# A change to a kernel

A Trainium2 kernel in raw Bass. Each change is traced through the code before it is run; then its result is given, and at the end why.

## The inputs

From the reference program:

~~~python
D_MODEL = 1024
BATCH = 1
SEQ = 256
DEPTH = 2
N_MEM = 256
HEAD_DIM = 64
MIX_WIDTH = D_MODEL
MEM_HEADS = 4
MEM_WIDTH = MEM_HEADS * HEAD_DIM
MAIN_WIDTH = MIX_WIDTH - MEM_WIDTH
SB_HEADS = MAIN_WIDTH // HEAD_DIM
CONV_WIDTH = 3
D_FF = -(-8 * D_MODEL // (3 * 256)) * 256
N_A_LAYERS = DEPTH // 2
N_B_LAYERS = DEPTH - N_A_LAYERS
BLOCK_Q = 128
EPS = 1e-6
CHUNK = 64
N_META = 16
Q_BLOCK = 128
N_MIXERS = 3
NEG_INF = -1e30
REL_BUCKETS = 32
REL_MAX_DIST = 128
REL_HEADS = 16
D_FF_2 = 2816
A_HEADS = 8
A_HD = 64
A_VD = 2 * A_HD
B_HEADS = 16
B_Q_RANK = 256
B_KV_RANK = 256
B_VD = 64
IDX_HEADS = 8
IDX_DIM = 64
TOPK_MAX = 256
C_Q_HEADS = 16
C_KV_HEADS = 2
C_GROUP = C_Q_HEADS // C_KV_HEADS
C_HD = 64
WINDOW = 128
WINDOW_CHUNKS = -(-WINDOW // CHUNK)
C_BEHIND = WINDOW_CHUNKS * CHUNK
_drawn_inputs = setup_inputs
def setup_inputs(seed=0):
    out = dict(first_inputs(seed))
    for name, value in second_inputs(seed + 1).items():
        if name != "x":
            out[name + "_2"] = value
    return out
def setup_inputs(seed=0):
    import zlib
    import numpy as np
    out = dict(_drawn_inputs(seed))
    spreads = {}
    factors = {'kv_norm': 2.742, 'mem_norm': 5.979, 'b_q_norm_2': 8.0}
    for name, (base, spread) in spreads.items():
        noise = np.random.default_rng([zlib.crc32(name.encode()), seed]).standard_normal(out[name].shape)
        drawn = base * np.exp(spread * noise) if base else spread * noise
        out[name] = __import__('jax').numpy.asarray(drawn.astype(out[name].dtype))
    for name, factor in factors.items():
        out[name] = (out[name] * factor).astype(out[name].dtype)
    return out
~~~

## The kernel

This version passes the check below. Parts that the changes do not touch are left out, as marked.

~~~python
from contextlib import ExitStack
import numpy as np
import concourse.bass as bass
from concourse import mybir
F32 = mybir.dt.float32
F32R = mybir.dt.float32r
ACT = mybir.ActivationFunctionType
ALU = mybir.AluOpType
AX = mybir.AxisListType
P = 128
D = 1024
KT = D // P
SEQ = 256
META = 16
TOK = META + SEQ
REAL = slice(META, TOK)
ALL = slice(0, TOK)
F = 2816
FT = F // P
HD = 64
# ... lines 21 to 24 left out
HEADS = 16
# ... lines 26 to 28 left out
SLOT = 3 * KT * P
# ... lines 30 to 32 left out
COL_A, COL_B, COL_M = slice(0, KEYS_A), slice(KEYS_A, KEYS_A + TOK), slice(KEYS_A + TOK, KEYS_A + TOK + META)
LOG = KEYS_A + TOK + META
# ... lines 35 to 47 left out
        self.name, self.count, self.dmas, self.size, self.first = name, count, dmas, size, None
class Chunks:
    def __init__(self, stages):
        self.stages, self.at, self.landed = stages, [], []
        total = [0, 0]
        for st in stages:
# ... lines 54 to 73 left out
def two_blocks(nc, A, out):
    st, chunks = plan()
    ctx = ExitStack()
    def sb(name, shape, dt=F32, where=ctx):
        return where.enter_context(nc.sbuf_tensor(name, shape, dt))
    def sem(name):
        return ctx.enter_context(nc.semaphore(name))
    with ctx:
        x = sb("x", [P, KT, TOK])
        xg_hi, xg_lo = sb("xg_hi", [P, KT, TOK], F32R), sb("xg_lo", [P, KT, TOK], F32R)
        y_hi, y_lo = sb("y_hi", [P, KT, TOK], F32R), sb("y_lo", [P, KT, TOK], F32R)
        raw = [sb(f"raw{s}", [P, SLOT]) for s in range(2)]
        w_hi = [sb(f"w_hi{s}", [P, SLOT], F32R) for s in range(2)]
        w_lo = [sb(f"w_lo{s}", [P, SLOT], F32R) for s in range(2)]
        rstd, lnv, ssq, sq = sb("rstd", [P, TOK]), sb("lnv", [P, TOK]), sb("ssq", [P, TOK]), sb("sq", [P, 2, TOK])
        ident, ones, halves, tri = (sb(n, [P, P]) for n in ("ident", "ones", "halves", "tri"))
        eps, gains, small = sb("eps", [P, 1]), sb("gains", [P, P + KT]), sb("small", [P, 4])
# ... lines 91 to 93 left out
        with ExitStack() as one:
# ... lines 95 to 104 left out
            with ExitStack() as ph:
                qkv = sb("qkv", [P, 2, 3, SEQ], F32, ph)
                cu, cy = sb("cu", [P, 2, SEQ + 2], F32, ph), sb("cy", [P, 2, SEQ], F32, ph)
                vn, pm, ptm = sb("vn", [P, 2, P], F32, ph), sb("pm", [P, 4, MEM], F32, ph), sb("ptm", [P, 2, 2 * SEQ], F32, ph)
                nm1, sm1, rs1 = (sb(n, [P, 4], F32, ph) for n in ("nm1", "sm1", "rs1"))
                zm, sl, spl = (sb(n, [P, 2, 384], F32, ph) for n in ("zm", "sl", "spl"))
                causal = sb("causal", [P, 384], F32, ph)
                first_sq = sb("first_sq", [P, KT, SEQ], F32, ph)
                rbT, brow = sb("rbT", [HEADS, 32], F32, ph), sb("brow", [HEADS, SPAN], F32, ph)
        bias = sb("bias", [P, HEADS, LOG])
        with ExitStack() as ph:
            act2_hi, act2_lo = sb("act2_hi", [P, FT, TOK], F32R, ph), sb("act2_lo", [P, FT, TOK], F32R, ph)
# ... lines 117 to 123 stand in the diff
            osq, oln, oy = (sb(n, [P, TOK], F32, ph) for n in ("osq", "oln", "oy"))
        with ExitStack() as ph:
            kk = sb("kk", [P, 2, TOK], F32, ph)
            cq_hi, cq_lo = sb("cq_hi", [P, 2, SEQ], F32R, ph), sb("cq_lo", [P, 2, SEQ], F32R, ph)
            kid, wi, top = sb("kid", [P, TOK], F32, ph), sb("wi", [P, 2, 8], F32, ph), sb("top", [P, 2, 8], F32, ph)
            rel, score, vb = sb("rel", [P, 2, LOGB], F32, ph), sb("score", [P, LOGB], F32, ph), sb("vb", [P, 3, D], F32, ph)
            ckn, uv = sb("ckn", [P, 2, TOK], F32, ph), sb("uv", [P, 2, HEADS, HD], F32, ph)
            lq, rq = sb("lq", [P, 4], F32, ph), sb("rq", [P, 4], F32, ph)
            bpt0 = sb("bpt0", [P, 2, SEQ], F32, ph)
# ... lines 133 to 144 left out
        ot = bias[:, 0:5, :].rearrange("p h c -> p (h c)")[:, 0:2 * D].rearrange("p (t n) -> p t n", n=D)
        gated_sq, gated_ssq = gate1, up1[:, 0, :]
        meta_sq, meta_ssq = up1[:, 1, 0:KT * META], up1[:, 1, KT * META:KT * META + META]
        final_rstd, input_ssq = sq[:, 0, :], sq[:, 1, :]
        bank = ctx.enter_context(nc.psum_tensor("bank", [P, 8, 512], F32))
        scratch = nc.dram_tensor("bias_rows", [HEADS, SPAN], F32, kind="Internal").ap()
        skewed = nc.dram_tensor("bias_copies", [P, HEADS, SPAN], F32, kind="Internal").ap()
        landed = [sem(f"landed{s}") for s in range(2)]
# ... lines 153 to 159 stand in the diff
        mem_in = [sem(f"mem_in{half}") for half in range(2)]
        rb_in, rows_built, rows_stored, rows_copied = (sem(n) for n in ("rb_in", "rows_built", "rows_stored", "rows_copied"))
        uv_in, bias_cleared, bias_in, bias_ready = sem("uv_in"), sem("bias_cleared"), sem("bias_in"), sem("bias_ready")
        ident_ready, consts, causal_ready = sem("ident_ready"), sem("consts"), sem("causal_ready")
        vecs_turned, gains_ready, meta_turned = sem("vecs_turned"), sem("gains_ready"), sem("meta_turned")
        turned, meta_hi, input_ready = sem("turned"), sem("meta_hi"), sem("input_ready")
        lam_dots, lam_exp = sem("lam_dots"), sem("lam_exp")
        sq_ready, ssq_ready, xg_hi_ready, xg_ready = sem("sq_ready"), sem("ssq_ready"), sem("xg_hi_ready"), sem("xg_ready")
        stats_done, ln_done, rstd_ready = sem("stats_done"), sem("ln_done"), sem("rstd_ready")
        gate_ready, silu_ready = sem("gate_ready"), sem("silu_ready")
        act_full, act_hi_ready, act_ready = sem("act_full"), sem("act_hi_ready"), sem("act_ready")
        y_full, y_hi_ready, y_ready = sem("y_full"), sem("y_hi_ready"), sem("y_ready")
        v_turned, v_ready, o_done = sem("v_turned"), sem("v_ready"), sem("o_done")
        m_scores, m_max, m_exp, m_probs = sem("m_scores"), sem("m_max"), sem("m_exp"), sem("m_probs")
        m_turned, m_pt = sem("m_turned"), sem("m_pt")
        s_scores, s_masked, s_log, s_soft = sem("s_scores"), sem("s_masked"), sem("s_log"), sem("s_soft")
        s_tails, s_loga, s_probs = sem("s_tails"), sem("s_loga"), sem("s_probs")
        a_sq, a_sums, a_rms, a_qk, a_vt, a_v = (sem(n) for n in ("a_sq", "a_sums", "a_rms", "a_qk", "a_vt", "a_v"))
        a_logits, a_max, a_exp, a_pd, a_turned, a_pt = (sem(n) for n in ("a_logits", "a_max", "a_exp", "a_pd", "a_turned", "a_pt"))
        a_o, a_osq, a_osum, a_orms, a_oy = (sem(n) for n in ("a_o", "a_osq", "a_osum", "a_orms", "a_oy"))
        i_cqs, i_cq_sum, i_rcq, i_cq, i_cq_hi, i_cq_ready = (sem(n) for n in ("i_cqs", "i_cq_sum", "i_rcq", "i_cq", "i_cq_hi", "i_cq_ready"))
        i_sq, i_sums, i_rms, i_ckn = (sem(n) for n in ("i_sq", "i_sums", "i_rms", "i_ckn"))
        i_kid, i_kk, i_wt, i_w, i_dot, i_rel, i_score = (sem(n) for n in ("i_kid", "i_kk", "i_wt", "i_w", "i_dot", "i_rel", "i_score"))
        i_vb, i_vb_out, i_mask, i_masked = sem("i_vb"), sem("i_vb_out"), sem("i_mask"), sem("i_masked")
        b_sq, b_sums, b_rq, b_logits, b_max, b_exp = (sem(n) for n in ("b_sq", "b_sums", "b_rq", "b_logits", "b_max", "b_exp"))
        a_padded, b_padded = sem("a_padded"), sem("b_padded")
        b_p, b_turned, b_pt, b_o = (sem(n) for n in ("b_p", "b_turned", "b_pt", "b_o"))
        out_turned, out_a, out_v, stored = sem("out_turned"), sem("out_a"), sem("out_v"), sem("stored")
        v_step, a_step, g_step = sem("v_step"), sem("a_step"), sem("g_step")
        xg = (xg_hi, xg_lo)
# ... lines 190 to 197 left out
        def width(c):
            return c.stop - c.start
# ... lines 200 to 203 left out
        def column(t, d):
            return t[:, d:d + 1] if isinstance(d, int) else t[:, bass.ds(d, 1)]
        def across(ap, n):
            return ap.unsqueeze(1).broadcast_to([ap.shape[0], n, ap.shape[1]])
        def landed_at(stage, i, s):
            return chunks.landed[stage.first + s] + 16 * stage.dmas * i
        def place(g):
            stage, i = chunks.at[g]
            return stage, i // 2, i % 2
        def rows_of(w):
            return w.rearrange({1: "(t p) -> t p", 2: "l (t p) -> (l t) p"}[len(w.shape)], p=P)
# ... lines 215 to 220 stand in the diff
            return bank[:, {0: 3, 6: 6}.get(e, 7), 0:width(prep_cols[e])]
        class FeedForward:
            def __init__(self, n, cols, feeds, scale, hi, lo, gate, up, act_cols):
                self.n, self.cols, self.feeds, self.scale = n, cols, feeds, scale
                self.prep = feeds - 1
                self.hi, self.lo, self.gate, self.up, self.act_cols = hi, lo, gate, up, act_cols
                self.ups, self.downs = st[f"up{n}"], st[f"down{n}"]
                self.acts = FT * n
        one_mem = (act1_hi, act1_lo, gate1, up1, slice(0, SEQ))
        two_mem = (act2_hi, act2_lo, gate2, up2, ALL)
        last_mem = (act2_hi, act2_lo, gate2, up2, slice(0, SEQ))
# ... lines 232 to 235 left out
        outs = [(st["wo0"], 2, REAL, order_one), (st["wo1"], 4, REAL, order_one),
                (st["wo2"], 8, ALL, list(range(KT))), (st["wo3"], 11, REAL, list(range(KT)))]
        INDEX_BANKS, VALUE_BANKS = (5, 6, 7, 3), (2, 7)
        out_banks = [(0, 1, 2, 3, 0, 1, 2, 3), (0, 1, 2, 4, 0, 1, 2, 4), (0, 1, 2, 6, 7, 1, 2, 6), (0, 1, 3, 4, 0, 1, 3, 4)]
        SHARED = ((3, 8), range(3, MT + 4))
        AHEAD = slice(2 * KT * P, 3 * KT * P)
        EARLY = 6
        def queries(c):
            return raw[c % 2][:, 2 * KT * P:].rearrange("p (r q) -> p r q", q=SEQ)
        LAST = 2
        def output_piece(n):
            return slice(D - LAST * P, D) if n else slice(0, D - LAST * P)
        def turned_output(n, t):
            if n:
# ... lines 250 to 256 stand in the diff
        @block.sync
        def _(sp):
            def tiles(w, lo=0, hi=None):
                w = w if hi is None else w[:, lo:hi]
                return w.rearrange("(k p) (j n) -> p k j n", p=P, n=P)
            def pick(v, j):
                return v[:, :, j, :] if isinstance(j, int) else v[:, :, bass.ds(j, 1), :].rearrange("p k a n -> p k (a n)")
            def part(s, q, n=KT * P):
                return raw[s][:, q * n:(q + 1) * n].rearrange("p (k n) -> p k n", n=P)
            def free(stage, c):
                g = stage.first + c
                if not isinstance(g, int) or g >= 2:
                    sp.wait_ge(rest_ready, g - 1)
            def load(stage, c, s, *sources):
                slot = (stage.first + s) % 2
                free(stage, c)
                for q, src in enumerate(sources):
                    sp.dma_start(part(slot, q), src).then_inc(landed[slot], 16)
            def mixer(stage, *columns):
                for c in range(stage.count):
                    load(stage, c, c % 2, *(pick(v, j + c) for v, j in columns))
                    if stage is st["mem0"]:
                        (x_input if c == 0 else other_vectors)()
# ... lines 280 to 285 stand in the diff
                    with sp.Fori(first, last) as i:
                        for s in range(2):
                            load(f.ups, 2 * i + s, s, pick(gate, 2 * i + s), pick(up, 2 * i + s))
                        if also:
                            also(i)
                v = tiles(down)
                with sp.Fori(0, KT // 2) as i:
                    for s in range(2):
                        slot = (f.downs.first + s) % 2
                        free(f.downs, 2 * i + s)
                        sp.dma_start(raw[slot][:, 0:F].rearrange("p (k n) -> p k n", n=P),
                                     pick(v, 2 * i + s)).then_inc(landed[slot], 16)
            def x_input():
                sp.dma_start(xin[:, :, :], A["x"][0].rearrange("(t p) n -> p t n", p=P)).then_inc(x_in, 16)
            def other_vectors():
                for w, r in ((A["ffn_norm"], G_FFN), (A["final_norm"], G_FINAL), (A["ln_ffn1_2"], G_FFN1), (A["ln_mix_2"], G_LNMIX),
                             (A["ln_ffn2_2"], G_FFN2), (A["conv_w"][0], G_CONV), (A["b_latent_norm_2"][0], G_LATENT), (A["b_q_norm_2"][0], G_BQ)):
                    src = rows_of(w)
                    sp.dma_start(vecs[r:r + src.shape[0], :], src).then_inc(vec_in, 16)
                sp.dma_start(vecs2[0:1, :], A["a_subln_2"]).then_inc(vec_in, 16)
                for r in range(2):
                    for half in range(2):
                        sp.dma_start(vecs2[1 + r:2 + r, half * HD:(half + 1) * HD], A["a_qk_norm_2"][0, r:r + 1, :]).then_inc(vec_in, 16)
                sp.dma_start(metain[:, :], A["meta_tokens_2"]).then_inc(meta_in, 16)
                sp.dma_start(lamb[:, :, :], bass.AP(A["a_lambda_2"].tensor, A["a_lambda_2"].offset, [[0, P], [HD, 4], [1, HD]])).then_inc(vec_in, 16)
            for half in range(2):
                t = slice(half * (D // 2), (half + 1) * (D // 2))
                sp.dma_start(memin[:, :, t], A["mem"][0].rearrange("(t p) n -> p t n", p=P)[:, :, t]).then_inc(mem_in[half], 16)
# ... lines 314 to 321 left out
            def load_bias(i):
                for col, q0, rows in ((COL_A, META, P), (COL_B, META + P, P), (COL_M, 0, META)):
                    windows = bass.AP(skewed.tensor, TOK - 1 - q0, [[HEADS * SPAN - 1, rows], [SPAN, HEADS], [1, width(col)]])
                    sp.dma_start(bias[0:rows, bass.ds(2 * i, 2), col], windows[:, bass.ds(2 * i, 2), :]).then_inc(bias_in, 16)
            sp.wait_ge(rows_stored, 16)
# ... lines 327 to 330 left out
            sp.wait_ge(rows_copied, 8 * 16)
            sp.wait_ge(bias_cleared, 1)
# ... lines 333 to 342 left out
            win, slot = st["win"], st["win"].first % 2
            free(win, 0)
            for q in range(2):
                sp.dma_start(part(slot, q), bw[:, :, q * P:(q + 1) * P]).then_inc(landed[slot], 16)
            sp.dma_start(part(slot, 2)[:, :, 0:8], bw[:, :, 576:584]).then_inc(landed[slot], 16)
            sp.dma_start(part(slot, 2)[:, :, 8:P], bw[:, :, 0:P - 8]).then_inc(landed[slot], 16)
            free(win, 1)
            for q in range(2):
                sp.dma_start(part(1 - slot, q), bw[:, :, 256 + q * P:256 + (q + 1) * P]).then_inc(landed[1 - slot], 16)
            for q in range(2):
                sp.dma_start(part(1 - slot, 2)[:, :, q * HD:(q + 1) * HD], bw[:, :, 512:576]).then_inc(landed[1 - slot], 16)
            uq = A["b_w_uq_2"][0].rearrange("(k p) (j n) -> p k j n", p=P, n=512)
            for stage, first in ((st["uqi"], 8), (st["uq"], 0)):
                for c in range(stage.count):
                    slot = (stage.first + c) % 2
                    free(stage, c)
                    sp.dma_start(raw[slot][:, 0:1024].rearrange("p (k n) -> p k n", n=512),
                                 uq[:, :, first + c, :]).then_inc(landed[slot], 16)
            out_projection(3, A["w_out_2"][1])
            second_ffn(5, A["ffn2_wi_2"][1], A["ffn2_wo_2"][1])
            for n in range(2):
                sp.wait_ge(out_a, n + 1)
                sp.wait_ge(out_v, n + 1)
                sp.dma_start(out[0].rearrange("(t p) n -> p t n", p=P)[:, :, output_piece(n)],
                             ot[:, :, output_piece(n)]).then_inc(stored, 16)
            sp.wait_ge(stored, 32)
        @block.gpsimd
        def _(gp):
            steps = [0]
            def settle(ins):
                steps[0] += 1
                ins.then_inc(g_step, 1)
                gp.wait_ge(g_step, steps[0])
            def split(g, a, b):
                slot, t = g % 2, slice(a, b)
                gp.wait_ge(head_ready, g + 1)
                return gp.tensor_tensor(w_lo[slot][:, t], raw[slot][:, t], w_hi[slot][:, t].bitcast(F32), ALU.subtract)
# ... lines 380 to 425 left out
            gp.wait_ge(rest_ready, 1)
            split(1, n, 2 * n)
            gp.wait_ge(tile_rest, first_tiles(st["mem0"], 1))
            split(1, 2 * n, 3 * n).then_inc(rest_ready, 1)
# ... lines 430 to 436 left out
            def feed_forward(f):
                with gp.Fori(0, FT // 2) as i:
                    for s in range(2):
# ... lines 440 to 442 left out
                        gp.wait_ge(drained, f.ups.first + c + 1)
                        gp.tensor_tensor(up, gate, up, ALU.mult).then_inc(act_full, 1)
                        gp.wait_ge(act_hi_ready, f.acts + c + 1)
                        gp.tensor_tensor(tile(f.lo, c, f.act_cols), up, tile(f.hi, c, f.act_cols).bitcast(F32),
                                         ALU.subtract).then_inc(act_ready, 1)
                if f.feeds == 5:
                    gp.wait_ge(bias_in, 8 * 48)
                    settle(gp.memset(bias[0:HD, :, META + HD:KEYS_A], NEG))
                    gp.memset(bias[0:HD, :, KEYS_A + TOK - HD:KEYS_A + TOK], NEG).then_inc(bias_ready, 1)
# ... lines 452 to 454 left out
            def split_chunks(layer):
                for c in SHARED[layer]:
                    g = st[f"mem{layer}"].first + c
                    gp.wait_ge(rest_ready, g)
                    if layer and c >= 4:
                        t = slice(0, KT * P)
                        gp.wait_ge(stick_head, c - 3)
                        gp.tensor_tensor(w_lo[g % 2][:, t], raw[g % 2][:, t], w_hi[g % 2][:, t].bitcast(F32), ALU.subtract)
                        split(g, KT * P, place(g)[0].size).then_inc(rest_ready, 1)
                    else:
                        split(g, 0, place(g)[0].size).then_inc(rest_ready, 1)
# ... lines 466 to 477 left out
            gp.memset(bias[:, :, COL_M], 0.0).then_inc(bias_cleared, 1)
# ... lines 479 to 481 left out
            gp.wait_ge(rest_ready, g)
            split(g, n, 3 * n // 2)
            gp.wait_ge(tile_rest, first_tiles(st["up2"], 2))
            split(g, 3 * n // 2, 2 * n).then_inc(rest_ready, 1)
            feed_forward(ffns[2])
            gp.wait_ge(weights_used, st["diff"].first)
            gp.memset(apt0[:, :], 0.0)
            gp.memset(avn[:, 0, :], 0.0).then_inc(a_padded, 1)
            for c in range(2, 8):
                g, n = st["diff"].first + c, KT * P
                gp.wait_ge(rest_ready, g)
                split(g, n, 2 * n)
# ... lines 494 to 503 stand in the diff
            gp.wait_ge(weights_used, st["win"].first + 1)
            gp.memset(bpt0[:, :, :], 0.0)
            gp.memset(vb[:, 0, :], 0.0).then_inc(b_padded, 1)
            for r in range(2):
                gp.dma_start(uv[:, r, :, :], A["b_w_uv_2"][0][:, r * P:(r + 1) * P, :].rearrange("h p n -> p h n")).then_inc(uv_in, 16)
            def add_squares(c):
                gp.wait_ge(drained, st["uq"].first + c + 1)
                gp.tensor_tensor(qs[:, 0:4:2, :], qs[:, 0:4:2, :], qs[:, 1:4:2, :], ALU.add).then_inc(b_sq, 1)
            gp.wait_ge(rest_ready, st["uq"].first + 1)
            split(st["uq"].first + 1, 0, st["uq"].size).then_inc(rest_ready, 1)
            add_squares(0)
            split(st["uq"].first + 2, 0, st["uq"].size).then_inc(rest_ready, 1)
# ... lines 516 to 528 left out
        def _(act):
            steps = [0]
            def settle(ins):
                steps[0] += 1
                ins.then_inc(a_step, 1)
                act.wait_ge(a_step, steps[0])
            def tables(name):
                act.preload_act_table_set(name)
            def split(stage, pair, s):
                g, slot = stage.first + 2 * pair + s, (stage.first + s) % 2
                act.wait_ge(landed[slot], landed_at(stage, pair, s))
                if not isinstance(g, int) or g >= 2:
                    act.wait_ge(weights_used, g - 1)
                act.activation(w_hi[slot][:, 0:stage.size], raw[slot][:, 0:stage.size], ACT.Copy).then_inc(head_ready, 1)
# ... lines 543 to 561 left out
            def inverse_rms(e):
                c = prep_cols[e]
                act.wait_ge(stats_done, e + 1)
                act.activation(lnv[:, c], stats_bank(e), ACT.Ln, bias=eps[:, 0:1], scale=1.0 / D).then_inc(ln_done, 1)
                act.wait_ge(ln_done, e + 1)
                act.activation(rstd_m[:, c] if e == 0 else rstd[:, c], lnv[:, c], ACT.Exp, scale=-0.5).then_inc(rstd_ready, 1)
            def y_head(n, d, c, src):
                act.activation(y_hi[:, d, c], src, ACT.Copy).then_inc(y_hi_ready, 1)
            def tile_ahead(stage):
# ... lines 571 to 573 left out
                act.activation(w_hi[g % 2][:, AHEAD], raw[g % 2][:, 0:KT * P], ACT.Copy).then_inc(tile_head, 1)
# ... lines 575 to 580 left out
            def split_first(g):
                act.wait_ge(landed[g], chunks.landed[g])
                for a, b, signal in ((0, 1, tile_head), (1, 3, head_ready)):
                    t = slice(a * KT * P, b * KT * P)
                    act.activation(w_hi[g][:, t], raw[g][:, t], ACT.Copy).then_inc(signal, 1)
# ... lines 586 to 608 left out
            def split_first_tile(g):
                act.wait_ge(landed[g % 2], chunks.landed[g])
                act.wait_ge(weights_used, g - 1)
                act.activation(w_hi[g % 2][:, 0:KT * P], raw[g % 2][:, 0:KT * P], ACT.Copy).then_inc(stick_head, 1)
            def split_others(g):
                t = slice(KT * P, place(g)[0].size)
                act.activation(w_hi[g % 2][:, t], raw[g % 2][:, t], ACT.Copy).then_inc(head_ready, 1)
            def stick_chain(u):
# ... lines 617 to 619 left out
                act.activation(soft_tail, sl[:, :, :], ACT.Ln, bias=ones[:, 0:1]).then_inc(s_log, 1)
# ... lines 621 to 623 left out
                act.activation(sl[:, :, :], zm[:, :, :], ACT.Exp).then_inc(s_probs, 1)
            def pair_end(n, d):
                act.wait_ge(o_done, n + 1)
                act.activation(y_hi[:, d, REAL], bank[:, 3, 0:SEQ], ACT.Copy).then_inc(y_hi_ready, 1)
            def first_mixers(layer):
                m = st[f"mem{layer}"]
                for c in range(2 + MT):
# ... lines 631 to 634 left out
                    if c < 2:
                        if not layer and c == 0:
                            act.wait_ge(lam_dots, 1)
                            act.activation(edots[:, :], dots[:, :], ACT.Exp).then_inc(lam_exp, 1)
# ... lines 639 to 643 left out
                            tile_ahead(st["wo1"])
                        pair_end(attends("stick", c - 2), c - 2)
                    else:
                        act.wait_ge(y_full, c - 1)
                        act.activation(y_hi[:, c - 2, REAL], cy[:, c % 2, :], ACT.Copy).then_inc(y_hi_ready, 1)
                if not layer:
                    tile_ahead(st["wo0"])
            def diff_mixer():
                first = st["diff"].first
                def head_of_output(b):
                    act.wait_ge(a_oy, b + 1)
                    act.activation(y_hi[:, b, :], oy[:, :], ACT.Copy).then_inc(y_hi_ready, 1)
                for i in range(10):
# ... lines 657 to 664 stand in the diff
                        act.wait_ge(a_turned, b + 1)
                        act.activation(apt[:, :], bank[:, 3, 0:384], ACT.Copy)
                        act.activation(apt0[0:META, :], bank[0:META, 4, 0:TOK], ACT.Copy).then_inc(a_pt, 1)
                    if i == 8:
                        g, n = first + 9, KT * P
                        act.wait_ge(landed[g % 2], chunks.landed[g])
                        act.wait_ge(weights_used, g - 1)
                        for q, signal in enumerate((tile_head, head_ready)):
                            t = slice(q * n, (q + 1) * n)
                            act.activation(w_hi[g % 2][:, t], raw[g % 2][:, t], ACT.Copy).then_inc(signal, 1)
# ... lines 675 to 677 left out
                    if 0 <= h < 8:
# ... lines 679 to 682 left out
                        act.activation(avn[:, 1:3, :], bank[:, 4, P:3 * P].rearrange("p (a b) -> p a b", b=P), ACT.Copy).then_inc(a_v, 1)
                    if i < 8:
                        act.wait_ge(parts_read, 2 * mixer_order(st["diff"], i) + 2)
                        act.activation(asq[:, :, :], aqkv[:, i % 2, 0:2, :], ACT.Square).then_inc(a_sq, 1)
# ... lines 687 to 692 left out
                    if b >= 0:
                        act.wait_ge(a_osum, b + 1)
                        settle(act.activation(oln[:, :], bank[:, 3, 0:TOK], ACT.Ln, bias=eps[:, 0:1], scale=1.0 / P))
                        act.activation(oln[:, :], oln[:, :], ACT.Exp, scale=-0.5).then_inc(a_orms, 1)
# ... lines 697 to 699 left out
                        tile_ahead(st["wo2"])
                head_of_output(7)
            def index():
# ... lines 703 to 708 left out
                act.activation(rcq[:, 0:SEQ], rcq[:, 0:SEQ], ACT.Exp, scale=-0.5).then_inc(i_rcq, 1)
# ... lines 710 to 719 left out
                act.activation(rck[:, :], rck[:, :], ACT.Exp, scale=-0.5).then_inc(i_rms, 1)
                split_ahead(uqi)
                for h in range(8):
# ... lines 723 to 725 left out
                    act.activation(rel[:, h % 2, :], bank[:, INDEX_BANKS[h % 4], 0:LOGB], ACT.Relu, scale=HD ** -0.5).then_inc(i_rel, 1)
# ... lines 727 to 732 left out
            def pick_mixer():
                index()
                first = st["uq"].first
                for i in range(11):
# ... lines 737 to 741 left out
                        tile_ahead(st["wo3"])
# ... lines 743 to 756 left out
                    if i >= 3:
                        act.wait_ge(b_o, i - 2)
                        act.activation(y_hi[:, i - 3, REAL], bank[:, 2, HD:HD + SEQ], ACT.Copy).then_inc(y_hi_ready, 1)
# ... lines 760 to 806 left out
            def feed_forward(f):
                ups, downs = f.ups, f.downs
# ... lines 809 to 814 left out
                def split_halves():
                    slot, n = downs.first % 2, F // 2
# ... lines 817 to 880 left out
        def _(v):
            steps = [0]
            def settle(ins):
                steps[0] += 1
                ins.then_inc(v_step, 1)
                v.wait_ge(v_step, steps[0])
            def split(stage, pair, s):
                g, slot, n = stage.first + 2 * pair + s, (stage.first + s) % 2, stage.size
                v.wait_ge(head_ready, g + 1)
                v.tensor_tensor(w_lo[slot][:, 0:n], raw[slot][:, 0:n], w_hi[slot][:, 0:n].bitcast(F32), ALU.subtract).then_inc(rest_ready, 1)
# ... lines 891 to 901 left out
            def tile_ahead(n):
                slot = (outs[n][0].first + 2) % 2
# ... lines 904 to 967 left out
            def stick_chain(u, take):
# ... lines 969 to 979 left out
                v.tensor_tensor(zm[:, :, :], zm[:, :, :], bank[:, 6:8, 0:384], ALU.subtract).then_inc(s_loga, 1)
                take(2)
            def pair_end(y_n, d):
                v.wait_ge(y_hi_ready, y_n + 1)
                v.tensor_tensor(y_lo[:, d, REAL], bank[:, 3, 0:SEQ], y_hi[:, d, REAL].bitcast(F32), ALU.subtract).then_inc(y_ready, 1)
# ... lines 985 to 993 left out
            def first_mixers(layer, e):
# ... lines 995 to 999 left out
                def take_part(u, p):
                    if u < 2:
                        factor, scale = (rstd_m[:, :], None) if p < 2 else (rstd[:, REAL], HD ** -0.5)
# ... lines 1003 to 1011 left out
                for c in range(2 + MT):
                    def next_part(p):
                        take_part(c + 1, p)
                    def split_next():
                        if c + 2 not in SHARED[layer]:
                            if c + 1 in SHARED[layer] or not layer and c == 0:
                                v.wait_ge(rest_ready, m.first + c + 2)
# ... lines 1019 to 1029 left out
                    else:
# ... lines 1031 to 1036 left out
                        v.tensor_tensor(y_lo[:, c - 2, REAL], cy[:, c % 2, :], y_hi[:, c - 2, REAL].bitcast(F32), ALU.subtract).then_inc(y_ready, 1)
# ... lines 1038 to 1040 left out
            def diff_mixer():
                stage = st["diff"]
                tiles = tuple(enumerate((COL_A, COL_B, COL_M)))
                v.wait_ge(rstd_ready, 8)
                v.wait_ge(bias_ready, 1)
                def rest_of_output(b):
                    v.wait_ge(y_hi_ready, 2 * KT + b + 1)
                    v.tensor_tensor(y_lo[:, b, :], oy[:, :], y_hi[:, b, :].bitcast(F32), ALU.subtract).then_inc(y_ready, 1)
                for i in range(10):
                    h, b = i - 1, i - 2
                    def take_part(p):
                        if i < 8:
                            take(stage, i, p, aqkv[:, i % 2, p, :], bank[:, p, 0:TOK], rstd[:, :])
                    if 0 <= h < 8:
# ... lines 1055 to 1061 stand in the diff
                    take_part(0)
                    if 0 <= h < 8:
                        if h < 6:
                            first_tile_of(stage.first + h + 2)
# ... lines 1066 to 1080 stand in the diff
                        settle(v.reciprocal(ars[:, :, :], asm[:, :, :]))
                        settle(v.tensor_scalar(ars[:, :, 1], ars[:, :, 1], lam[:, 0:1], None, ALU.mult))
                        for t, c in tiles:
                            ins = v.tensor_scalar(apd[:, c], al[:, 1, c], ars[:, t, 1:2], None, ALU.mult)
                        settle(ins)
                        for t, c in tiles:
                            ins = v.scalar_tensor_tensor(out=apd[:, c], in0=al[:, 0, c], scalar=ars[:, t, 0:1], in1=apd[:, c],
# ... lines 1088 to 1098 left out
            def index():
# ... lines 1100 to 1112 left out
                v.tensor_tensor(cq_lo[:, :, :], cq[:, :, :], cq_hi[:, :, :].bitcast(F32), ALU.subtract).then_inc(i_cq_ready, 1)
# ... lines 1114 to 1132 left out
                tiles = tuple(enumerate((COL_A, COL_B)))
# ... lines 1134 to 1153 left out
            def pick_mixer():
                index()
                first = st["uq"].first
                tiles = [(t, col, e) for t, col in enumerate((COL_A, COL_B)) for e in range(2)]
                for i in range(2, 11):
# ... lines 1159 to 1171 left out
                    if i < 9:
                        if i == 2:
                            v.wait_ge(rest_ready, first + 3)
# ... lines 1175 to 1216 left out
                first_tile_of(st["up2"].first + 2)
            def feed_forward(f, before_last=None):
                ups, downs, e = f.ups, f.downs, f.feeds
# ... lines 1220 to 1222 left out
                late = f.prep in (2, 4, 8, 11)
                if late:
                    split(ups, 1, 0)
                v.wait_ge(rstd_ready, f.prep + 1)
# ... lines 1227 to 1230 left out
                def split_halves():
                    slot, half = downs.first % 2, F // 2
                    for q, (there, count, signal) in enumerate(((half_head, f.n + 1, half_rest), (head_ready, downs.first + 1, rest_ready))):
                        t = slice(q * half, (q + 1) * half)
                        v.wait_ge(there, count)
                        v.tensor_tensor(w_lo[slot][:, t], raw[slot][:, t], w_hi[slot][:, t].bitcast(F32), ALU.subtract).then_inc(signal, 1)
                def up(c, s, first, split_next):
                    v.wait_ge(weights_used, ups.first + c + 1)
                    if not first:
                        v.wait_ge(act_ready, f.acts + c - 1)
                    v.tensor_tensor(f.gate[:, s, f.act_cols], bank[:, 2 * s, 0:n], rstd[:, f.cols], ALU.mult).then_inc(gate_ready, 1)
                    v.tensor_tensor(f.up[:, s, f.act_cols], bank[:, 2 * s + 1, 0:n], rstd[:, f.cols], ALU.mult).then_inc(drained, 1)
                    if split_next:
                        split_next()
                def split_next(s):
                    if f.prep != 6:
                        split(ups, 1, s)
                    elif s == 1:
                        v.wait_ge(rest_ready, ups.first + 3)
# ... lines 1250 to 1268 left out
                def down(d, s, next_weights=None):
                    v.wait_ge(weights_used, downs.first + d + 1)
                    add_to_x(d, 4 + s, f.cols, f.scale).then_inc(drained, 1)
# ... lines 1272 to 1303 left out
        def _(pe):
            mm = pe.matmul
            def product(to, slot, at, moving, cols, order=range(KT), before=None, start=True, stop=True):
                hi, lo = moving
                for i, k in enumerate(order):
                    if before:
                        before(i, k)
                    w = slice(at + k * P, at + (k + 1) * P)
# ... lines 1312 to 1317 stand in the diff
            def stats(e):
                c = prep_cols[e]
                pe.wait_ge(ssq_ready, KT * (e + 1))
                if e:
                    pe.wait_ge(rstd_ready, e)
                mm(stats_bank(e), lhsT=ones[:, :], rhs=ssq[:, c], start=True, stop=True).then_inc(stats_done, 1)
            def input_stats():
                pe.wait_ge(ssq_ready, 7 * KT)
                pe.wait_ge(rstd_ready, 5)
                mm(stats_bank(5), lhsT=ones[:, :], rhs=ssq[:, REAL], start=True, stop=True).then_inc(stats_done, 1)
                mm(stats_bank(6)[:, 0:META], lhsT=ones[:, :], rhs=meta_ssq, start=True, stop=True)
                mm(stats_bank(6)[:, REAL], lhsT=ones[:, :], rhs=gated_ssq, start=True, stop=True).then_inc(stats_done, 1)
# ... lines 1330 to 1433 left out
            def first_mixers(layer, e):
# ... lines 1435 to 1437 left out
                for u in range(3 + MT):
                    g, n = m.first + u, KT * layer + u
                    for p in range(3):
                        if steps[0] and p == 0 and u != 1:
                            steps[0]()
                        if u == 1 and p == 0:
                            tiles = 3 if layer else 6
# ... lines 1445 to 1511 left out
                stage, steps = st["diff"], [diff_steps(h) for h in range(8)]
# ... lines 1513 to 1602 left out
            def latent_product(g, b, tiles=range(4)):
                for t in tiles:
                    to = bank[:, b + t // 2, (t % 2) * SEQ:(t % 2 + 1) * SEQ]
# ... lines 1606 to 1611 left out
            def pick_queries(c):
                g = st["uq"].first + c
                pe.wait_ge(rest_ready, g + 1)
# ... lines 1615 to 1619 left out
            def pick_steps(c):
                def logits():
# ... lines 1622 to 1627 left out
                    late = 1 if c == 7 else 0
# ... lines 1629 to 1696 left out
                early(3, 3, range(2, EARLY))
            def out_piece(n, i, q, order, before=None, **flags):
                stage, _, cols, _ = outs[n]
                at = AHEAD.start if (i, q) == (2, 0) else q * KT * P
                return product(bank[:, out_banks[n][2 * i + q], 0:width(cols)], (stage.first + i) % 2, at, (y_hi, y_lo), cols,
                               order, before, **flags)
            def y_there(n, first=0):
# ... lines 1704 to 1710 stand in the diff
                if n < 3 and p < 2:
                    pe.wait_ge(parts_read, 16 * (n + 1) - 1 + p)
                else:
                    pe.wait_ge(drained, outs[n][0].first)
                if n == 1 and p == 3:
                    pe.wait_ge(s_masked, MT)
                elif n > 1 and p > 2 or n == 3 and i:
                    pe.wait_ge(a_max if n == 2 else b_max, 8)
                out_piece(n, i, q, [outs[n][3][j] for j in places], y_there(n, places[0]), start=0 in places, stop=False)
            def out_projection(n, *done):
                stage, _, _, order = outs[n]
                for i in range(4):
                    g = stage.first + i
                    for q in range(2):
                        if q == 1 or i != 2 or len(done) < 5:
# ... lines 1726 to 1731 stand in the diff
                            d = done[2 * i + q]
                            ins = out_piece(n, i, q, order[d:], y_there(n, d), start=False)
                        else:
                            ins = out_piece(n, i, q, order, y_there(n) if i == 0 else None)
# ... lines 1736 to 1749 stand in the diff
                if f.prep == 6:
# ... lines 1751 to 1757 stand in the diff
                else:
                    up(0, 0, operand(f.prep))
                    up(1, 1, between=lambda: stats(f.prep))
                with pe.Fori(1, FT // 2) as i:
                    for s in range(2):
                        up(2 * i + s, s)
                def acts_there(i, k):
                    if k in (0, FT - 2):
                        pe.wait_ge(act_ready, f.acts + (FT if k else FT - 2))
                def down(d, s, before):
                    pe.wait_ge(drained, downs.first + d - 1)
                    product(bank[:, 4 + s, 0:n], (downs.first + s) % 2, 0, (f.hi, f.lo), f.act_cols, range(FT), before).then_inc(weights_used, 1)
                def halves_there(i, k):
                    if k == 0:
                        pe.wait_ge(half_rest, f.n + 1)
                    if k == FT // 2:
                        pe.wait_ge(rest_ready, downs.first + 1)
                    acts_there(i, k)
                down(0, 0, halves_there)
                pe.wait_ge(rest_ready, downs.first + 2)
                down(1, 1, acts_there)
                with pe.Fori(1, KT // 2 - 1) as i:
                    for s in range(2):
                        pe.wait_ge(rest_ready, downs.first + 2 * i + s + 1)
                        down(2 * i + s, s, None)
                for s in range(2):
# ... lines 1784 to 1786 left out
                    pe.wait_ge(rest_ready, downs.first + d + 1)
# ... lines 1788 to 1822 left out
~~~

## The check

Each version is built for the chip and then run in the instruction-level simulator with its race detector on. The run must end, and the outputs must be finite and agree with the reference within bounds. A version can fail by a data race, a semaphore race, a deadlock, NaN or inf, wrong values, a read of memory that it has not written, or a refusal by the build. The simulator fills memory that was never written with NaN and refuses most reads of bytes that still belong to an earlier tile.

## Change 1, to the kernel above

~~~diff
--- before.py
+++ after.py
@@ -117,7 +117,7 @@
             gate2, up2 = sb("gate2", [P, 2, TOK], F32, ph), sb("up2", [P, 2, TOK], F32, ph)
         with ExitStack() as ph:
             aqkv = sb("aqkv", [P, 2, 3, TOK], F32, ph)
-            asq, aln, avn = sb("asq", [P, 2, TOK], F32, ph), sb("aln", [P, 2, TOK], F32, ph), sb("avn", [P, 3, P], F32, ph)
+            asq, avn = sb("asq", [P, 2, TOK], F32, ph), sb("avn", [P, 3, P], F32, ph)
             al, apd = sb("al", [P, 2, LOG], F32, ph), sb("apd", [P, LOG], F32, ph)
             anm, asm, ars = (sb(n, [P, 3, 2], F32, ph) for n in ("anm", "asm", "ars"))
             apt, apt0 = sb("apt", [P, 384], F32, ph), sb("apt0", [P, TOK], F32, ph)
@@ -153,7 +153,7 @@
         head_ready, rest_ready = sem("head_ready"), sem("rest_ready")
         half_head, half_rest = sem("half_head"), sem("half_rest")
         tile_head, tile_rest = sem("tile_head"), sem("tile_rest")
-        stick_head = sem("stick_head")
+        stick_head, wo2_tile = sem("stick_head"), sem("wo2_tile")
         weights_used, drained = sem("weights_used"), sem("drained")
         parts, parts_read = sem("parts"), sem("parts_read")
         x_in, meta_in, vec_first, vec_in = (sem(n) for n in ("x_in", "meta_in", "vec_first", "vec_in"))
@@ -215,6 +215,7 @@
         def mem_exps(q):
             return bank[:, 4 + q // 2, (q % 2) * MEM:(q % 2 + 1) * MEM]
         soft_tail = bank[:, 4:6, 0:384]
+        qk_norms = bank[:, 6:8, 0:TOK]
         def input_tile(n):
             return bank[:, n // 2, (n % 2) * SEQ:(n % 2 + 1) * SEQ]
         def stats_bank(e):
@@ -250,7 +251,7 @@
                 return bank[:, 6 + t, 0:LAST * P]
             return bank[:, 2 * t:2 * t + 2, :].rearrange("p a b -> p (a b)")[:, output_piece(0)]
         def first_tiles(stage, c):
-            return {"mem0": c + 1, "wo0": 3, "wo1": 4, "up2": 5, "diff": 5 + c - 1, "wo2": 11 + c, "wo3": 14}[stage.name]
+            return {"mem0": c + 1, "wo0": 3, "wo1": 4, "up2": 5, "diff": 5 + c - 1, "wo2": 10 + c, "wo3": 13}[stage.name]
         def mixer_order(stage, u):
             return {"mem0": 0, "conv": 2, "mem1": 8, "stick": 10, "diff": 16}[stage.name] + u
         block = ctx.enter_context(nc.Block())
@@ -280,6 +281,8 @@
             def out_projection(n, w):
                 v = tiles(w)
                 for c in range(4):
+                    if n == 2 and c == 3:
+                        sp.wait_ge(wo2_tile, 1)
                     load(outs[n][0], c, c % 2, pick(v, 2 * c), pick(v, 2 * c + 1))
             def feed_forward(f, gate, up, down, beside=None):
                 for first, last, also in ((0, 8, beside), (8, FT // 2, None)):
@@ -494,10 +497,8 @@
                 gp.wait_ge(tile_rest, first_tiles(st["diff"], c))
                 split(g, 2 * n, 3 * n).then_inc(rest_ready, 1)
             g = st["wo2"].first + 1
-            gp.wait_ge(rest_ready, g)
-            split(g, n, 3 * n // 2)
-            gp.wait_ge(tile_rest, first_tiles(st["wo2"], 1))
-            split(g, 3 * n // 2, 2 * n).then_inc(rest_ready, 1)
+            gp.wait_ge(tile_head, 5)
+            gp.tensor_tensor(w_lo[g % 2][:, 0:n], raw[g % 2][:, 0:n], w_hi[g % 2][:, 0:n].bitcast(F32), ALU.subtract).then_inc(wo2_tile, 1)
             sums(8)
             feed_forward(ffns[3])
             feed_forward(ffns[4])
@@ -657,8 +658,8 @@
                     h, b = i - 1, i - 2
                     if 0 <= h < 8:
                         act.wait_ge(a_sums, h + 1)
-                        settle(act.activation(aln[:, :, :], bank[:, 6:8, 0:TOK], ACT.Ln, bias=eps[:, 0:1], scale=1.0 / HD))
-                        act.activation(aln[:, :, :], aln[:, :, :], ACT.Exp, scale=-0.5).then_inc(a_rms, 1)
+                        settle(act.activation(qk_norms, qk_norms, ACT.Ln, bias=eps[:, 0:1], scale=1.0 / HD))
+                        act.activation(qk_norms, qk_norms, ACT.Exp, scale=-0.5).then_inc(a_rms, 1)
                     if b > 0:
                         head_of_output(b - 1)
                     if b >= 0:
@@ -1055,7 +1056,7 @@
                         v.wait_ge(a_rms, h + 1)
                         for m in range(2):
                             ins = v.scalar_tensor_tensor(out=aqkv[:, h % 2, m, :], in0=aqkv[:, h % 2, m, :], scalar=small[:, 1 + m:2 + m],
-                                                         in1=aln[:, m, :], op0=ALU.mult, op1=ALU.mult)
+                                                         in1=qk_norms[:, m, :], op0=ALU.mult, op1=ALU.mult)
                         ins.then_inc(a_qk, 1)
                     if b > 0:
                         rest_of_output(b - 1)
@@ -1066,15 +1067,15 @@
                         elif h == 6:
                             v.wait_ge(rest_ready, stage.first + h + 2)
                             split_ahead(stage.first + h)
-                        else:
-                            g, t = stage.first + h + 2, slice(0, KT * P)
-                            v.wait_ge(tile_head, 5)
-                            v.tensor_tensor(w_lo[g % 2][:, t], raw[g % 2][:, t], w_hi[g % 2][:, t].bitcast(F32), ALU.subtract).then_inc(tile_rest, 1)
                         v.wait_ge(a_logits, h + 1)
                         settle(v.tensor_tensor(al[:, :, :], bank[:, 6:8, 0:LOG], bias[:, h:HEADS:8, :], ALU.add))
                         for t, c in tiles:
                             ins = v.tensor_reduce(anm[:, t, :], al[:, :, c], AX.X, ALU.max, negate=True)
                         ins.then_inc(a_max, 1)
+                        if h == 7:
+                            g, t = st["wo2"].first + 1, slice(KT * P, 2 * KT * P)
+                            v.wait_ge(head_ready, g + 1)
+                            v.tensor_tensor(w_lo[g % 2][:, t], raw[g % 2][:, t], w_hi[g % 2][:, t].bitcast(F32), ALU.subtract).then_inc(rest_ready, 1)
                     take_part(1)
                     if 0 <= h < 8:
                         v.wait_ge(a_exp, h + 1)
@@ -1312,6 +1313,19 @@
                     mm(to, lhsT=w_hi[slot][:, w], rhs=hi[:, k, cols], start=start and i == 0, stop=False)
                     mm(to, lhsT=w_hi[slot][:, w], rhs=lo[:, k, cols], start=False, stop=False)
                     ins = mm(to, lhsT=w_lo[slot][:, w], rhs=hi[:, k, cols], start=False, stop=stop and i == len(order) - 1)
+                return ins
+            def heads_first(to, slot, at, moving, cols, order, before, lows_ready, start=True, stop=True):
+                hi, lo = moving
+                for i, k in enumerate(order):
+                    if before:
+                        before(i, k)
+                    w = w_hi[slot][:, at + k * P:at + (k + 1) * P]
+                    mm(to, lhsT=w, rhs=hi[:, k, cols], start=start and i == 0, stop=False)
+                    mm(to, lhsT=w, rhs=lo[:, k, cols], start=False, stop=False)
+                lows_ready()
+                for i, k in enumerate(order):
+                    ins = mm(to, lhsT=w_lo[slot][:, at + k * P:at + (k + 1) * P], rhs=hi[:, k, cols], start=False,
+                             stop=stop and i == len(order) - 1)
                 return ins
             def operand(e):
                 return lambda i, k: pe.wait_ge(xg_ready, xg_first[e] + k + 1)
@@ -1704,7 +1718,9 @@
                 return lambda i, k: pe.wait_ge(y_ready, KT * n + first + i + 1)
             def early(n, p, places=range(EARLY)):
                 i, q = p // 2, p % 2
-                if p == 4 or (n, p) == (2, 2):
+                if (n, p) == (2, 2):
+                    pe.wait_ge(wo2_tile, 1)
+                elif p == 4:
                     pe.wait_ge(tile_rest, first_tiles(outs[n][0], i))
                 else:
                     pe.wait_ge(rest_ready, outs[n][0].first + i + 1)
@@ -1726,6 +1742,12 @@
                             pe.wait_ge(drained, max(g - 1, stage.first))
                         if i == 2 and q == 0:
                             pe.wait_ge(tile_rest, first_tiles(stage, i))
+                        elif i == 2:
+                            pe.wait_ge(head_ready, g + 1)
+                            cols = outs[n][2]
+                            ins = heads_first(bank[:, out_banks[n][2 * i + q], 0:width(cols)], g % 2, q * KT * P, (y_hi, y_lo), cols, order, None,
+                                              lambda: pe.wait_ge(rest_ready, g + 1))
+                            continue
                         else:
                             pe.wait_ge(rest_ready, g + 1)
                         if 2 * i + q < len(done):
@@ -1736,14 +1758,22 @@
                     ins.then_inc(weights_used, 1)
             def feed_forward(f, before_last=None):
                 ups, downs, n = f.ups, f.downs, width(f.cols)
+                late = f.prep not in (6, 9)
                 def up(c, s, before=None, between=None):
-                    pe.wait_ge(rest_ready, ups.first + c + 1)
+                    def lows_ready():
+                        pe.wait_ge(rest_ready, ups.first + c + 1)
+                    heads = late and isinstance(c, int) and c < 2
+                    if heads:
+                        pe.wait_ge(head_ready, ups.first + c + 1)
+                    else:
+                        lows_ready()
                     pe.wait_ge(drained, ups.first + c - 1)
                     pieces = [range(KT)] if before is None else [range(KT - 2), range(KT - 2, KT)]
                     for tiles in pieces:
                         for q in range(2):
-                            ins = product(bank[:, 2 * s + q, 0:n], (ups.first + s) % 2, q * KT * P, xg, f.cols, tiles,
-                                          before if q == 0 else None, start=0 in tiles, stop=KT - 1 in tiles)
+                            at = (bank[:, 2 * s + q, 0:n], (ups.first + s) % 2, q * KT * P, xg, f.cols, tiles, before if q == 0 else None)
+                            flags = {"start": 0 in tiles, "stop": KT - 1 in tiles}
+                            ins = heads_first(*at, lows_ready, **flags) if heads and q == 0 and 0 in tiles else product(*at, **flags)
                             if between and q == 0:
                                 between()
                     ins.then_inc(weights_used, 1)
@@ -1751,7 +1781,7 @@
                     up(0, 0, operand(5))
                     input_stats()
                     up(1, 1)
-                elif f.prep == 9:
+                elif not late:
                     up(0, 0, operand(f.prep))
                     stats(f.prep)
                     up(1, 1)
~~~

### Trace

1. The hunks, in order.
 - SBUF: `aln` (2 × 272 × 4 = 2176 bytes) goes, so later tensors of the diff phase move down.
 - New semaphore `wo2_tile`; new view `qk_norms = bank[:, 6:8, 0:TOK]`.
 - `first_tiles`: wo2 from 11+c to 10+c, wo3 from 14 to 13.
 - Sync queue: a wait on `wo2_tile` before wo2 chunk 3.
 - GpSimd: its low part of wo2 chunk 1 changes from the second tile to the first tile, signalled by `wo2_tile`.
 - ScalarE: Ln and Exp in place in banks 6 and 7. VectorE reads `qk_norms`.
 - VectorE, h = 7: the first tile's low part goes; the second tile's low part comes after `a_max` and increments `rest_ready`.
 - TensorE: `heads_first`; `early(2, 2)` waits for `wo2_tile`; `out_projection` (i = 2, q = 1) and the first two `up` chunks wait for `head_ready`, then for `rest_ready`.

2. Removing `aln`. The diff phase shares addresses with `act2_hi`, which spans 22 × 272 × 4 = 23936 bytes per partition. Do tensors that moved meet a live neighbour? The earliest writes are GpSimd's memsets of `apt0` and `avn`, after `gp.wait_ge(weights_used, st["diff"].first)`. That count means that every down product of FFN 2 has finished, and those products consumed the activations. On the other side, FFN 3 writes this memory only after wo2 has consumed all of y, which follows the heads. The printed lines leave no live overlap, and the sum only shrinks.

3. `qk_norms` legality. Both ScalarE operands are fp32 in PSUM, 272 columns in each of two banks, 1088 bytes of 2048. The Trainium skill's PSUM page allows 4-byte writes from ScalarE. `settle` separates Ln from Exp. VectorE takes `aqkv` from SBUF, a `[P, 1]` scalar and one tensor from PSUM, within the skill's limit of one PSUM tensor input. The bytes come from the sums product, then Ln, then Exp; `a_rms` orders the read.

4. Who writes banks 6 and 7 while VectorE now reads them? Before, the banks were free after Ln; now they are held until the multiply ends. The next users shown are the logits, which VectorE reads as `bank[:, 6:8, 0:LOG]`. Logits need normalised q and k, hence `a_qk`, incremented by the m = 1 multiply; VectorE runs its queue in order, so m = 0 is finished too. `early(2, 3)` uses bank 6 but waits for `a_max` 8. Parts go to banks 0 to 2, turned probabilities to 3 and 4. The body of `diff_steps` is left out, but no printed line puts another writer there.

5. Counts of `tile_rest`. Up to up2 the count is 5. `first_tile_of` runs for h = 0..5 and gives 6..11, matching `5 + c - 1` for c = 2..7. The h = 7 increment, formerly 12, has gone. The next is wo2 chunk 2's tile: 12 = 10 + 2. Then wo3: 13. `first_tiles(st["wo2"], 1)` has no remaining waiter. The counts agree.

6. wo2 chunk 1, with F = diff.first and g = F+9. ScalarE at i = 8 waits for `weights_used` g-1, writes tile 0 (`tile_head`, value 5 as in the old VectorE wait), then tile 1 (`head_ready`, g+1).
 - GpSimd waits for `tile_head` 5 and writes `w_lo[g % 2][:, 0:n]`; `n` is KT*P from the loop above. The old slot contents are free through ScalarE's wait.
 - VectorE waits for `head_ready` g+1 and writes columns 1024 to 2048, so the two low writes are disjoint.

7. Can the `rest_ready` increments change order? GpSimd's chunk c = 7 makes F+8. VectorE at h = 6 waits for `first + 8`, then its split makes F+9. At h = 7 the same engine makes F+10 = g+1. The transfer of the increment from GpSimd to VectorE keeps one ordered chain.

8. Is raw reused too early? `free` for wo2 chunk 3 waits for `rest_ready` of at least g+1, which no longer covers GpSimd's read of `raw[g % 2][:, 0:n]`. The new `sp.wait_ge(wo2_tile, 1)` precedes exactly that load (n == 2, c == 3), and first+3 has the slot of first+1. ScalarE's later write of `w_hi` there waits for that load, so it also follows GpSimd's read of `w_hi`. Closed.

9. Does TensorE see the low tile? `early(2, 2)` waits for `wo2_tile`, and its tile starts at `0 * KT * P`. `early(2, 3)` waits for `rest_ready` first+2 = g+1, VectorE's increment for tile 1. The later remainder of (1, 0) waits only for `rest_ready`, but `early(2, 2)` precedes it on the same queue. The call itself stands in left-out lines; the special case for it is in the passing code.

10. Deadlock at h = 7? VectorE, after `a_max` 8, waits for ScalarE's head split at i = 8. Before that split ScalarE waits for `a_sums`, `a_oy` for b = 5, `a_turned` for b = 6, `landed[g % 2]` and `weights_used` F+8. VectorE's share of these lies in i = 7 or earlier. GpSimd needs only `tile_head`. No wait leads back to the stalled VectorE instruction.

11. `heads_first`. Each k adds hi×hi and hi×lo, then `lows_ready()`, then lo×hi. `start` is only on i = 0 of the first loop, `stop` on the last low product. For (i, q) = (2, 1), `at` is 1024, `before` is None as before, and `continue` leaves `ins` set for `weights_used`. Would `continue` drop a `done[5]` start? `len(done) < 5` and p == 4 as the largest special piece point to at most five entries; the calls are left out. `head_ready` g+1 implies ScalarE's w_hi for the chunk.

12. `up` for c = 0 and 1. FFN 2 and FFN 4 (prep 6 and 9) stay on `product`. Otherwise `up(0, 0, operand)` runs pieces 0..5 and 6..7: the first q = 0 piece uses heads first and waits for `rest_ready`, so q = 1 and the second piece follow it. `up(1, 1, between)` calls `lows_ready` before `stats`. Bank availability is still `drained` ups.first+c-1: for c = 0, wo chunk 2 is drained, freeing banks 0 and 1; for c = 1, chunk 3 too. For n = 2, bank 1 was p = 5 of chunk 2, hence covered. All the same waits still precede each TensorE increment, so no cycle arises.

13. Weighing. No fault follows from the printed lines. The riskiest new access is VectorE's read of banks 6 and 7 up to `a_qk`, closed by the logits' dependence on that semaphore; next is raw under GpSimd, closed by `sp.wait_ge(wo2_tile, 1)`. The remaining risk lies in left-out diff steps and `done` lists. The forecast is a pass.

Verdict before the run: it passes the check (chance of passing: 85 in 100).

### Result

The version passed the check. It also gave the right result on a Trainium2 chip.

## Why change 1 passed

A near version failed with a data race:

~~~text
RaceCondition: Single-core race (core 0)
WRITE(raw1) without proper synchronization with prior op READ(raw1) which is Pool instruction #293, but this WRITE is only synchronized with Pool instructions through #292. The current op is SDMA packets on HWDGE queue of SP (qSPDynamicHW) engines 0,1,2,3,4,5,6,7,8,9,10,11,12,13,14,15 (#300 on engine 0).
Prior Instruction I-1389 :  PL TensorTensor wait:S[tile_head]>=5 out=[dt.float32r@w_lo1_set:[[3072, 128], [1, 1024]]] in=[dt.float32@raw1_set:[[3072, 128], [1, 1024]], dt.float32@w_hi1_set:[[3072, 128], [1, 1024]]] op=AluOpType.subtract  update:S[tile_rest]++1
[cut]
~~~

From that version to this one:

~~~diff
--- before.py
+++ after.py
@@ -154,5 +154,5 @@
         half_head, half_rest = sem("half_head"), sem("half_rest")
         tile_head, tile_rest = sem("tile_head"), sem("tile_rest")
-        stick_head = sem("stick_head")
+        stick_head, wo2_tile = sem("stick_head"), sem("wo2_tile")
         weights_used, drained = sem("weights_used"), sem("drained")
         parts, parts_read = sem("parts"), sem("parts_read")
@@ -252,5 +252,5 @@
             return bank[:, 2 * t:2 * t + 2, :].rearrange("p a b -> p (a b)")[:, output_piece(0)]
         def first_tiles(stage, c):
-            return {"mem0": c + 1, "wo0": 3, "wo1": 4, "up2": 5, "diff": 5 + c - 1, "wo2": 11 + c, "wo3": 14}[stage.name]
+            return {"mem0": c + 1, "wo0": 3, "wo1": 4, "up2": 5, "diff": 5 + c - 1, "wo2": 10 + c, "wo3": 13}[stage.name]
         def mixer_order(stage, u):
             return {"mem0": 0, "conv": 2, "mem1": 8, "stick": 10, "diff": 16}[stage.name] + u
@@ -282,4 +282,6 @@
                 v = tiles(w)
                 for c in range(4):
+                    if n == 2 and c == 3:
+                        sp.wait_ge(wo2_tile, 1)
                     load(outs[n][0], c, c % 2, pick(v, 2 * c), pick(v, 2 * c + 1))
             def feed_forward(f, gate, up, down, beside=None):
@@ -497,5 +499,5 @@
             g = st["wo2"].first + 1
             gp.wait_ge(tile_head, 5)
-            gp.tensor_tensor(w_lo[g % 2][:, 0:n], raw[g % 2][:, 0:n], w_hi[g % 2][:, 0:n].bitcast(F32), ALU.subtract).then_inc(tile_rest, 1)
+            gp.tensor_tensor(w_lo[g % 2][:, 0:n], raw[g % 2][:, 0:n], w_hi[g % 2][:, 0:n].bitcast(F32), ALU.subtract).then_inc(wo2_tile, 1)
             sums(8)
             feed_forward(ffns[3])
@@ -1717,5 +1719,7 @@
             def early(n, p, places=range(EARLY)):
                 i, q = p // 2, p % 2
-                if p == 4 or (n, p) == (2, 2):
+                if (n, p) == (2, 2):
+                    pe.wait_ge(wo2_tile, 1)
+                elif p == 4:
                     pe.wait_ge(tile_rest, first_tiles(outs[n][0], i))
                 else:
~~~

The place most easily broken is the reuse of `raw[g % 2]` after wo2 chunk 1. Before the change, GpSimd's last read of that slot came before its `rest_ready` increment, so `free`, which waits `sp.wait_ge(rest_ready, g - 1)`, covered it when chunk 3 was loaded. After the change VectorE makes that increment, and GpSimd's subtraction of the first tile is not covered by the `rest_ready` count that `free` waits for. The line that keeps it right is `sp.wait_ge(wo2_tile, 1)`, placed before the load with `n == 2 and c == 3`, the next load into that slot; GpSimd increments `wo2_tile` on that very subtraction.

The near version had no such wait. Its message names the pair: Pool instruction #293, a TensorTensor with `wait:S[tile_head]>=5` reading `raw1_set` and incrementing `tile_rest`, against a write of `raw1` by DMA packets of the SP queue, ordered only after Pool instruction #292. The read is the GpSimd line of the diff; the load is likely wo2 chunk 3, which the message does not name.

The deciding rule comes from the message and the code: a DMA that overwrites a buffer must be ordered after each engine's last read of it. The same version ran correctly on the chip.

The trace in hindsight. Step 8 decided it: it saw that `rest_ready` "no longer covers GpSimd's read" and closed this with the wait on `wo2_tile`; the near version's race confirms the first half, and the pass of this version, which has the wait, the second. Recounted: `tile_rest` 5, then 6 to 11, then 12 and 13, as step 5 says; the `rest_ready` chain F+8, F+9, F+10 fits the printed waits. Step 4 is too wide where it says that no printed line puts another writer in banks 6 and 7: `out_banks` also puts wo2's piece 4 in bank 7, but `early` holds that piece behind `a_max` 8 as well, so the conclusion stands. Steps 4, 9 and 11 rested partly on left-out lines: the body of `diff_steps`, the call of `early(2, 2)` and the `done` lists. The pass settles these doubts for the simulator, and the chip run gave the right result as well.

To carry over. When the increment that frees a shared slot moves to another engine, check that the load into that slot still waits for every engine that reads it, including the one that no longer makes the increment.
